# A change to a kernel

A Trainium2 kernel in Tile. Each change is traced through the code before it is run; then its result is given, and at the end why.

## The inputs

From the reference program:

~~~python
D_MODEL = 1024
BATCH = 1
SEQ = 256
DEPTH = 1
N_META = 16
BLOCK_Q = 128
EPS = 1e-6
MLA_HEADS = 8
MLA_Q_RANK = 256
MLA_KV_RANK = 256
MLA_NOPE_DIM = 64
MLA_ROPE_DIM = 32
MLA_V_DIM = 64
MLA_QK_DIM = MLA_NOPE_DIM + MLA_ROPE_DIM
ROPE_THETA = 10000.0
DIFF_HEADS = 4
DIFF_HEAD_DIM = 64
DIFF_V_DIM = 2 * DIFF_HEAD_DIM
DIFF_QK_WIDTH = DIFF_HEADS * 2 * DIFF_HEAD_DIM
DIFF_V_WIDTH = DIFF_HEADS * DIFF_V_DIM
NUM_BUCKETS = 32
MAX_DISTANCE = 128
_S1 = MLA_Q_RANK
_S2 = _S1 + MLA_KV_RANK
_S3 = _S2 + MLA_ROPE_DIM
_S4 = _S3 + DIFF_QK_WIDTH
_S5 = _S4 + DIFF_QK_WIDTH
IN_WIDTH = _S5 + DIFF_V_WIDTH
IN_SPLITS = (_S1, _S2, _S3, _S4, _S5)
MIX_WIDTH = MLA_HEADS * MLA_V_DIM + DIFF_V_WIDTH
PEER_HEADS = 8
PEER_N_KEYS = 128
PEER_N_EXPERTS = PEER_N_KEYS * PEER_N_KEYS
PEER_TOPK = 16
PEER_QUERY_DIM = 256
PEER_SUBKEY_DIM = PEER_QUERY_DIM // 2
PEER_CHUNK = 128
MEM_LEN = 256
HEAD_DIM = 64
CONV_CH = D_MODEL // 4
MOBA_WIDTH = D_MODEL // 2
GLA_WIDTH = D_MODEL // 4
def setup_inputs(seed=0):
    out = dict(first_inputs(seed))
    for name, value in second_inputs(seed + 1).items():
        if name != "x":
            out[name + "_2"] = value
    return out
def setup_inputs(seed=0):
    import zlib
    import numpy as np
    out = dict(_drawn_inputs(seed))
    spreads = {}
    factors = {'mla_q_norm': 5.27,
     'mla_kv_norm': 4.521,
     'mla_qk_norm_q': 5.222,
     'mla_qk_norm_k': 5.171,
     'sc_conv_b_2': 6.914,
     'gla_b_gate_2': 8.0,
     'gla_norm_g_2': 4.787,
     'norm_xattn_g_2': 8.0,
     'norm_mem_g_2': 8.0,
     'ffn_conv_b_2': 27.752,
     'norm_ffn_g_2': 8.0}
    for name, (base, spread) in spreads.items():
        noise = np.random.default_rng([zlib.crc32(name.encode()), seed]).standard_normal(out[name].shape)
        drawn = base * np.exp(spread * noise) if base else spread * noise
        out[name] = __import__('jax').numpy.asarray(drawn.astype(out[name].dtype))
    for name, factor in factors.items():
        out[name] = (out[name] * factor).astype(out[name].dtype)
    return out
~~~

## The kernel

This version passes the check below. Parts that the changes do not touch are left out, as marked.

~~~python
import math
from contextlib import ExitStack
import numpy as np
import concourse.bass as bass
import concourse.tile as tile
from concourse import mybir
F32 = mybir.dt.float32
F32R = mybir.dt.float32r
F16 = mybir.dt.float16
U32 = mybir.dt.uint32
AF = mybir.ActivationFunctionType
OP = mybir.AluOpType
AX = mybir.AxisListType
TABLED = (AF.Exp, AF.Sqrt, AF.Gelu, AF.Silu, AF.Ln)
EPS = 1e-6
P = 128
NM = 16
T = 256
S = NM + T
D = 1024
KD = D // P
NEG = -1e30
FF = 2752
NF = 22
NSLOT = 96
ORDER = "dk dk k k dk k k dk k v k v v dq q q dq q q dq q q dq q q dk dk dk dk q dq dq dq dq"
AREA = {"s1": 16384, "s2": 6656, "s3": 6656}
def _plan():
    g = []
    def add(name, n, first=0):
        g.extend((name, i) for i in range(first, first + n))
    for name, n, first in (("ckv", 2, 0), ("kr", 1, 0), ("cq", 2, 0), ("dk", 2, 0), ("ukn", 1, 0), ("dk", 2, 2),
                           ("uv", 1, 0), ("dq", 1, 0), ("uq", 1, 0), ("dq", 2, 1), ("uq", 1, 1), ("dq", 1, 3),
                           ("dv", 4, 0), ("woa", 4, 0), ("wob", 4, 0), ("wq", 16, 0)):
        add(name, n, first)
    add("u", NSLOT)
    for j in range(0, P - NSLOT, 2):
        add("v", 2, j)
        add("u", 2, NSLOT + j)
    add("v", NSLOT, P - NSLOT)
    for name, n in (("xk", 2), ("glr", 1), ("gk", 1), ("gq", 1), ("mk", 4), ("mq", 4), ("mv", 4), ("gv", 2),
                    ("go", 2), ("cc", 2), ("ch", 2), ("cb", 2), ("wob2", 4), ("woa2", 4), ("xq", 2), ("xv", 2),
                    ("xo", 2)):
        add(name, n)
    for f in range(NF):
        g += [("ua", f), ("ug", f)] + [("dn", f - 1)] * (f > 0)
    g.append(("dn", NF - 1))
    return g
PLAN = _plan()
def _stat(w):
    k, m = w.shape
    b = w.reshape(k // P, P, m // P, P).transpose(2, 0, 1, 3).reshape(-1, 8, P, P)
    return b.transpose(0, 2, 1, 3)
def _mov(w):
    k, n = w.shape
    j = 1024 // n
    return w.reshape(k // (P * j), j, P, n).transpose(0, 2, 1, 3)
_SWAP = np.concatenate([np.arange(16, 32), np.arange(0, 16)])
def _pad_cols(w, n):
    return np.concatenate([w, np.zeros((w.shape[0], n - w.shape[1]), w.dtype)], 1)
def _units(i):
    w = i["w_in"][0]
    uq = i["mla_w_uq"][0].reshape(256, 8, 96)
    ukv = i["mla_w_ukv"][0].reshape(256, 8, 128)
    kr = w[:, 512:544]
    kr = np.concatenate([kr, kr[:, _SWAP]] * 2, 1)
    r = uq[:, :, 64:]
    r = np.concatenate([r, r[:, :, _SWAP]], 2)
    even, odd = np.concatenate([uq[:, :, :64], r], 2), np.concatenate([r, uq[:, :, :64]], 2)
    uq = np.concatenate([(odd if h % 2 else even)[:, h] for h in range(8)], 1)
    wo, wo2 = i["w_out"][0], i["w_out_2"][0]
    wo2 = np.concatenate([wo2[768:], wo2[:256], wo2[256:768]], 0)
    w2 = i["w_in_2"][0]
    kv = i["xattn_wkv_2"][0]
    up = i["ffn_w_up_2"][0]
    dn = i["ffn_w_down_2"][0]
    dn = np.concatenate([dn, np.zeros((NF * P - FF, D), dn.dtype)], 0)
    c = np.ascontiguousarray
    return {
        "dk": _stat(w[:, 1056:1568]), "dq": _stat(w[:, 544:1056]), "dv": np.concatenate([_mov(w[:, 1568:1824]), _mov(w[:, 1824:2080])], 0),
        "ckv": _stat(w[:, 256:512]), "kr": _stat(kr), "cq": _stat(w[:, 0:256]),
        "ukn": _stat(c(ukv[:, :, :64]).reshape(256, 512)), "uv": _mov(c(ukv[:, :, 64:]).reshape(256, 512)),
        "uq": _stat(uq), "woa": _stat(wo[:512]), "wob": _stat(wo[512:]),
        "xk": _stat(kv[:, :256]), "xv": _mov(kv[:, 256:]),
        "wq": _stat(i["peer_w_query"][0]),
        "u": i["peer_u"][0].reshape(P, P, KD, P).transpose(0, 3, 2, 1),
        "v": i["peer_v"][0].reshape(P, P, KD, P),
        "mk": _stat(w2[:, 1280:1792]), "mq": _stat(w2[:, 768:1280]), "mv": _mov(w2[:, 1792:2304]),
        "gq": _stat(w2[:, 2304:2432]), "gk": _stat(w2[:, 2432:2560]), "gv": _mov(w2[:, 2560:2816]),
        "go": _mov(w2[:, 2816:3072]), "glr": _stat(_pad_cols(w2[:, 3072:3088], P)),
        "cb": _stat(w2[:, 0:256]), "cc": _stat(w2[:, 256:512]), "ch": _stat(w2[:, 512:768]),
        "woa2": _stat(wo2[:512]), "wob2": _stat(wo2[512:]), "xq": _stat(i["xattn_wq_2"][0]), "xo": _stat(i["xattn_wo_2"][0]),
        "ua": _stat(_pad_cols(up[:, :FF], NF * P)), "ug": _stat(_pad_cols(up[:, FF:], NF * P)),
        "dn": dn.reshape(NF, P, KD, P),
    }
def _cols(v):
    return np.ascontiguousarray(np.reshape(v, (-1, P)).T)
def _vec_list(i):
    def pad(v):
        return np.concatenate([v, np.zeros(P - v.size, v.dtype)])[:, None]
    def halves(v):
        v = np.asarray(v).reshape(-1, 2, FF)
        z = np.zeros((v.shape[0], 2, NF * P - FF), v.dtype)
        return np.concatenate([_cols(np.concatenate([v, z], 2)[a]) for a in range(v.shape[0])], 1)
    two = lambda v: np.concatenate([v, v])[:, None]
    rope = lambda v: np.concatenate([v[64:], v[64:][_SWAP]] * 2)[:, None]
    rb = np.zeros((P, 4), np.float32)
    rb[:32] = i["rel_bias"]
    wg = np.zeros((P, P), np.float32)
    wg[:16] = i["gla_w_gate_2"][0]
    out = [
        ("attn", _cols(i["attn_norm"][0])), ("ffn", _cols(i["ffn_norm"][0])),
        ("qn", _cols(i["mla_q_norm"][0])), ("kvn", _cols(i["mla_kv_norm"][0])),
        ("gqn", two(i["mla_qk_norm_q"][0][:64])), ("gkn", two(i["mla_qk_norm_k"][0][:64])),
        ("gqr", rope(i["mla_qk_norm_q"][0])), ("gkr", rope(i["mla_qk_norm_k"][0])),
        ("dqn", two(i["diff_q_norm"][0])), ("dkn", two(i["diff_k_norm"][0])),
        ("subln", _cols(i["diff_subln"][0])),
        ("lamq", np.concatenate([pad(i["diff_lambda_q1"][0]), pad(i["diff_lambda_q2"][0])], 1)),
        ("lamk", np.concatenate([pad(i["diff_lambda_k1"][0]), pad(i["diff_lambda_k2"][0])], 1)),
        ("relb", rb), ("mem", _cols(i["norm_mem_g_2"][0])), ("mix", _cols(i["norm_mix_g_2"][0])),
        ("xat", _cols(i["norm_xattn_g_2"][0])), ("ffn2", _cols(i["norm_ffn_g_2"][0])),
        ("fin", _cols(i["final_norm_g_2"])),
        ("scw", np.concatenate([_cols(i["sc_conv_w_2"][0][j]) for j in range(3)], 1)),
        ("scb", _cols(i["sc_conv_b_2"][0])), ("gb", _cols(i["gla_b_gate_2"][0])),
        ("gng", two(i["gla_norm_g_2"][0])), ("wg", wg),
        ("fcw", halves(i["ffn_conv_w_2"][0])), ("fcb", halves(i["ffn_conv_b_2"][0])),
    ]
    return out
VEC = {}
_o = 0
for _n, _w in (("attn", 8), ("ffn", 8), ("qn", 2), ("kvn", 2), ("gqn", 1), ("gkn", 1), ("gqr", 1), ("gkr", 1),
               ("dqn", 1), ("dkn", 1), ("subln", 1), ("lamq", 2), ("lamk", 2), ("relb", 4), ("mem", 8), ("mix", 8),
               ("xat", 8), ("ffn2", 8), ("fin", 8), ("scw", 6), ("scb", 2), ("gb", 1), ("gng", 1), ("wg", P),
               ("fcw", 6 * NF), ("fcb", 2 * NF)):
    VEC[_n] = (_o, _w)
    _o += _w
NVEC = _o
def _bucket(d):
    n = np.maximum(d, 0)
    nf = np.maximum(n, 1).astype(np.float32)
    large = 16 + (np.log(nf / np.float32(16)) / np.float32(math.log(8.0)) * np.float32(16)).astype(np.int32)
    return np.where(n < 16, n, np.minimum(large, 31))
NR = 400
def _consts():
    f = np.float32
    p = np.arange(P)
# ... lines 147 to 149 left out
    c["iota"] = np.tile(p.astype(f), (P, 1))
# ... lines 151 to 169 left out
    e["far"] = np.tile(np.where(d >= 0, 0.0, NEG).astype(f), (P, 1))
# ... lines 171 to 173 left out
CST, EAR = {}, {}
# ... lines 175 to 179 left out
def _feat(x):
    return np.ascontiguousarray(x.T.reshape(KD, P, -1).transpose(1, 0, 2))
# ... lines 182 to 199 left out
    def __init__(self, t, view, box, shape, chain, dt):
        self.t, self.view, self.box, self.shape, self.chain, self.dt = t, view, box, tuple(shape), chain, dt
    def _of(self, view):
        off = view.__array_interface__["data"][0] - self.t.base
        p0, f0 = divmod(off, self.t.free)
        f1 = f0 + 1 + sum((n - 1) * s for n, s in zip(view.shape[1:], view.strides[1:]))
        return (p0, p0 + view.shape[0], f0, f1)
    def __getitem__(self, idx):
        if self.view is not None:
            v = self.view[idx]
            return _Ref(self.t, v, self._of(v), v.shape, self.chain + (("i", idx),), self.dt)
        s = np.broadcast_to(np.zeros(1, np.int8), self.shape)[idx].shape
        return _Ref(self.t, None, self.box, s, self.chain + (("i", idx),), self.dt)
    def bitcast(self, dt):
        return _Ref(self.t, self.view, self.box, self.shape, self.chain + (("b", dt),), dt)
    def to_broadcast(self, shape):
        return _Ref(self.t, None, self.box, shape, self.chain + (("t", tuple(shape)),), self.dt)
    def rearrange(self, pattern, shape, **kw):
        return _Ref(self.t, None, self.box, shape, self.chain + (("r", pattern, kw),), self.dt)
    def via(self, fn, shape):
        return _Ref(self.t, None, self.box, shape, self.chain + (("f", fn),), self.dt)
    def real(self):
        a = self.t.tile
        for c in self.chain:
            if c[0] == "i":
                a = a[c[1]]
            elif c[0] == "b":
                a = a.bitcast(c[1])
            elif c[0] == "f":
                a = c[1](a)
            elif c[0] == "t":
                a = a.to_broadcast(list(c[1]))
            else:
                a = a.rearrange(c[1], **c[2])
        return a
class _Tile(_Ref):
    __slots__ = ("tag", "tile", "uses", "base", "free", "log", "seq", "keep", "name", "last")
    def __init__(self, shape, dt, tag, name):
        keep = np.empty(shape, np.int8)
        self.keep, self.tag, self.name = keep, tag, name
        self.base = keep.__array_interface__["data"][0]
        self.free = int(np.prod(shape[1:]))
        self.tile, self.uses, self.log, self.seq, self.last = None, 0, [], None, None
        _Ref.__init__(self, self, keep, (0, shape[0], 0, self.free), shape, (), dt)
# ... lines 244 to 246 left out
LAG = {"pe": 0.0, "v": 130.0, "s": 143.0, "g": 130.0, "q": 0.0}
class _Engine:
    def __init__(self, flow, name):
        self._flow, self._name = flow, name
    def __getattr__(self, meth):
        return lambda *a, **k: self._flow.op(self._name, meth, a, k)
class Flow:
    def __init__(self, tc, nc):
        self.tc, self.nc = tc, nc
        self.ops, self.tags, self.order = [], {}, {}
        self.bias, self.window, self.psum, self.hold = 0, 60, (), ()
        for n in ("pe", "v", "s", "g", "q"):
            setattr(self, n, _Engine(self, n))
        self.real = {"pe": nc.tensor, "v": nc.vector, "s": nc.scalar, "g": nc.gpsimd, "q": nc.sync}
    def tag(self, tag, pool, bufs):
        self.tags[tag] = (pool, bufs)
        self.order[tag] = []
    def tile(self, shape, dt, tag, name=None):
        t = _Tile(shape, dt, tag, name or tag)
        return t
    def op(self, eng, meth, args, kw):
# ... lines 268 to 276 left out
        ins = [a for a in refs if not any(a is b for b in o.outs)]
        deps = set(h.n for h in self.hold)
        for a in ins:
            self._track(o, a, False, deps)
        for a in o.outs:
            self._track(o, a, True, deps)
# ... lines 283 to 313 left out
        def free(a):
            return int(np.prod(a.shape[1:]))
# ... lines 316 to 358 left out
    def schedule(self):
# ... lines 360 to 384 left out
        def fits(o):
            need = {}
            for t in o.tiles:
                if id(t) not in alive:
                    k = need.get(t.tag, 0)
                    if t.seq != nxt[t.tag] + k or busy[t.tag] + k >= self.tags[t.tag][1]:
                        return False
                    need[t.tag] = k + 1
            return True
        dma_free = 0.0
        while done < len(ops):
            progress = False
            for e in self.real:
                if clock[e] > now or not ready[e]:
# ... lines 399 to 456 left out
                                                    for e, r in ready.items() if r]))
            now = events[0][0]
            while events and events[0][0] <= now:
                _, kind, n = heapq.heappop(events)
                if kind == 0:
                    o = ops[n]
                    done += 1
                    for t in o.tiles:
                        uses[id(t)] -= 1
                        if not uses[id(t)]:
                            busy[t.tag] -= 1
                    for u in users[n]:
                        same = ops[u].eng == o.eng and o.meth != "dma_start"
                        heapq.heappush(events, (now + (LAG[o.eng] if same else 200.0), 1, u))
                elif kind == 1:
                    left[n] -= 1
                    if not left[n]:
                        heapq.heappush(ready[ops[n].eng], (ops[n].prio, n))
        self.span = now
        return result
    def emit(self):
        def real(a):
            return a.real() if isinstance(a, _Ref) else a
        order = self.schedule()
        left = {}
        with self.tc.manual_schedule():
            for o in order:
                for t in o.tiles:
                    if t.tile is None:
                        pool, bufs = self.tags[t.tag]
                        t.tile = pool.tile(list(t.keep.shape), t.dt, name=t.name, tag=t.tag, bufs=bufs)
                f = getattr(self.real[o.eng], o.meth)
                f(*[real(a) for a in o.args], **{k: real(a) for k, a in o.kw.items()})
def build(tc, A, O, stop=None):
    with ExitStack() as ctx:
        _build(tc, tc.nc, ctx, A, O, stop)
def _build(tc, nc, ctx, A, O, stop):
    fl = Flow(tc, nc)
    PE, V, SC, G, Q = fl.pe, fl.v, fl.s, fl.g, fl.q
    def pool(name, **kw):
        return ctx.enter_context(tc.tile_pool(name=name, bufs=1, **kw))
    sb, pp = pool("sb"), pool("pp", space=bass.MemoryType.PSUM)
    dr = pool("dr", space=bass.MemoryType.DRAM)
    for tag, bufs in (("raw", 4), ("wh", 3), ("wl", 3), ("ch", 3), ("cl", 3), ("sm", 20), ("t", 4), ("u", 2), ("hs", 6), ("acc", 2)):
        fl.tag(tag, sb, bufs)
    for tag in ("d", "g", "s", "p"):
        fl.tag(tag, pp, 2)
    fl.psum = ("d", "g", "s", "p")
    fl.tag("dram", dr, 1)
    def one(shape, dt, name):
        fl.tag(name, sb, 1)
        return fl.tile(shape, dt, name)
    vec = one([P, NVEC], F32, "vec")
    cst = one([P, A["cst"].shape[1]], F32, "cst")
    eps = one([P, 2], F32, "eps")
    h1 = one([P, KD, T], F32, "h1")
    ah = one([P, KD, T], F32R, "ah")
    al = one([P, KD, T], F32R, "al")
    for tag in ("s1", "s2", "s3"):
        fl.tag(tag, sb, 1)
    def area(tag, dt=F32):
        t = fl.tile([P, AREA[tag]], dt, tag)
        at = [0]
        def reg(*dims, back=None):
            n = int(np.prod(dims))
            off = at[0] if back is None else back
            assert off + n <= AREA[tag], (tag, off, dims)
            if back is None:
                at[0] += n
            a = t[:, off:off + n]
            return Grid(a, dims) if len(dims) == 2 else a
        reg.at, reg.tile = at, t
        return reg
    class Grid:
        def __init__(self, flat, dims):
            self.flat, self.dims = flat, dims
        def __getitem__(self, idx):
            if not isinstance(idx, tuple):
                idx = (idx,)
            idx = idx + (slice(None),) * (3 - len(idx))
            r, a, b = idx
            n, m = self.dims
            if isinstance(a, int):
                b0, b1, _ = b.indices(m)
                return self.flat[r, a * m + b0:a * m + b1]
            a0, a1, _ = a.indices(n)
            f = self.flat[r, a0 * m:a1 * m]
            f = f.rearrange("p (a b) -> p a b", (f.shape[0], a1 - a0, m), a=a1 - a0)
            return f[:, :, b]
    def v_(name, j=0, n=1, rows=slice(None)):
        o = VEC[name][0] + j
        return vec[rows, o:o + n]
    def c_(name, rows=slice(None)):
        o, n = CST[name]
        return cst[rows, o:o + n]
    ident = c_("ident")
    def sm(n=8):
        return fl.tile([P, 32], F32, "sm")[:, :n]
    def bank(tag, name=None):
        return fl.tile([P, 512], F32, tag, name)
    state = {"i": 0, "by": ("s", "v")}
    def unit(name, hi=None, lo=None):
        hi, lo = hi or state["by"][0], lo or state["by"][1]
        i = state["i"]
        assert PLAN[i][0] == name, (PLAN[i], name)
        state["i"] = i + 1
        raw = fl.tile([P, 8, P], F32, "raw")
        Q.dma_start(raw, A["st"][i])
        wh = fl.tile([P, 8, P], F32R, "wh")
        wl = fl.tile([P, 8, P], F32R, "wl")
        if hi == "s":
            SC.activation(wh, raw, AF.Copy)
        else:
            V.tensor_copy(wh, raw)
        (V if lo == "v" else G).tensor_sub(wl, raw, wh.bitcast(F32))
        return wh, wl
    def mm3(out, lh, ll, rh, rl, start, stop, **kw):
        PE.matmul(out, lh, rh, start=start, stop=False, **kw)
        PE.matmul(out, lh, rl, start=False, stop=False, **kw)
        PE.matmul(out, ll, rh, start=False, stop=stop, **kw)
    def stat8(o, w, xh, xl, cols):
        wh, wl = w
        for k in range(8):
            mm3(o, wh[:, k], wl[:, k], xh[:, k, cols], xl[:, k, cols], k == 0, k == 7)
    def dense(name, xh, xl, cols, n, tag="d"):
        o = bank(tag, name)[:, :n]
        stat8(o, unit(name), xh, xl, cols)
        return o
    def split(src, hi, lo):
        o = SC.activation(hi, src, AF.Copy)
        V.tensor_sub(lo, src, hi.bitcast(F32))
        return o
    def inv_sqrt(out, acc, scale, e):
        o = SC.activation(out, acc, AF.Sqrt, scale=scale, bias=e)
        V.reciprocal(out, out)
        return o
    def mov(w, n):
        return [a.rearrange("p (k a) c -> p k (a c)", (P, 1024 // n, n), k=1024 // n) for a in w]
    TT = [slice(0, P), slice(P, 2 * P)]
    ALL, XS = slice(0, S), slice(NM, S)
    VC = [slice(0, P), slice(NM, NM + P), slice(NM + P, S)]
    E1, E96 = eps[:, 0:1], eps[:, 1:2]
    KT = [(0, NM), (NM, NM + P), (NM + P, S)]
    QT = [(0, P), (P, 2 * P)]
    def square(src, n, scale=1.0):
        q = fl.tile([P, S], F32, "t")[:, :n]
        SC.activation(q, src, AF.Square, scale=scale)
        return q
    def spread(r, c0, cs, toks, wide=False, tag="g"):
        o = bank(tag)
        for c, (lo, hi) in enumerate(toks):
            n, j = hi - lo, c0 + cs * c
            a = r[:n, j:j + P] if wide else r[:n, j:j + 1].to_broadcast([n, P])
            PE.transpose(o[:, lo:hi], a, c_("ident", slice(0, n))[:, :n])
        return o
    def total(o, sqs, vc):
        for c, sl in enumerate(vc):
            for j, q in enumerate(sqs):
                PE.matmul(o[:, c:c + 1], q[:, sl], c_("one"), start=j == 0, stop=j == len(sqs) - 1)
    def squares(x, n, parts, step, early=None):
        acc = None
        for k in range(0, parts, step):
            q = fl.tile([P, 2 * S], F32, "u")[:, :step * n]
            SC.activation(q.rearrange("p (a b) -> p a b", (P, step, n), a=step), x[:, k:k + step], AF.Square)
            if k + step >= parts and early is not None:
                SC.activation(early, q[:, 0:1], AF.Sqrt)
            if acc is not None:
                V.tensor_add(acc, acc, q)
            else:
                acc = q
        return [acc[:, j * n:(j + 1) * n] for j in range(step)]
    def tok_norm(x, rows=True):
        o = bank("g")
        r = sm(8)
        sq = squares(x, T, KD, 2, r[:, 2:3])
        total(o, sq, TT)
        inv_sqrt(r[:, 0:2], o[:, 0:2], 1.0 / D, E1)
        return r, spread(r, 0, 1, QT)[:, :T] if rows else None
    def gained(x, gain, hi, lo):
        SC.activation(hi, x, AF.Copy, scale=gain)
        V.scalar_tensor_tensor(lo, x, gain, hi.bitcast(F32), op0=OP.mult, op1=OP.subtract)
    r1, r2, r3 = area("s1"), area("s2"), area("s3", F32R)
    x = r1(KD, S)
    SC.dma_start(vec[:, 0:8], A["vec"][:, 0:8])
    for k in range(0, KD, 2):
        (SC if k % 4 else Q).dma_start(x[:, k:k + 2], A["xt"][:, k:k + 2])
        if k == 0:
            pre = [unit("ckv", "v")]
    tmp = r2(4416)
    mask = r2(S)
    ear = tmp[:, 0:EAR["mask"][0]]
    def e_(name, rows=slice(None)):
        o, n = EAR[name]
        return ear[rows, o:o + n]
    V.memset(eps[:, 0:1], EPS)
    V.memset(eps[:, 1:2], 96 * EPS)
    nh, nl = r3(KD, S), r3(KD, S)
    ckh, ckl, cqh, cql = r3(2, S), r3(2, S), r3(2, T), r3(2, T)
    mq = r1(8, T, back=0)
    old = r1.at[0]
    mk = r1(8, S)
    dk, dq, dv, mv = r1(4, S), r1(4, T), r1(3, 512), r1(3, 512)
    ckv, cq = r1(2, S), r1(2, T)
    tb, tbr = r1(4, S), Grid(tmp[:, 2944:2944 + 4 * S], (4, S))
    kr, krt, tk, rs = (r1(S) for j in range(4))
    tq = [r1(T) for j in range(2)]
    oo, om = r1(2, 512), r1(2, 512)
    rb, wide = r2(NR), r2(1536)
    for k in range(KD):
        gained(x[:, k], v_("attn", k), nh[:, k], nl[:, k])
    Q.dma_start(vec[:, 8:], A["vec"][:, 8:])
    state["by"] = ("v", "g")
    Q.dma_start(cst, A["cst"])
    pre.append(unit("ckv"))
    Q.dma_start(ear, A["ear"][:, 0:EAR["mask"][0]])
    Q.dma_start(mask, A["ear"][:, EAR["mask"][0]:])
    oc = [bank("d")[:, :S] for j in range(2)]
    for j in range(2):
        stat8(oc[j], pre[j], nh, nl, ALL)
        V.tensor_copy(ckv[:, j], oc[j])
    o = bank("g")
    total(o, squares(x, S, KD, 2), VC)
    r = sm(12)
    rx, em = r[:, 0:3], r[:, 3:6]
    V.tensor_scalar(r[:, 6:9], o[:, 0:3], 1.0 / D, EPS, op0=OP.mult, op1=OP.add)
    V.tensor_scalar(em, r[:, 6:9], EPS, None, op0=OP.mult)
    SC.activation(r[:, 9:12], r[:, 6:9], AF.Sqrt)
    V.reciprocal(rx, r[:, 9:12])
    SC.activation(rs, spread(rx, 0, 1, KT)[:, :S], AF.Copy)
    def inv_rms(acc, m, n, scale, em):
        t = sm(32)[:, :m * n]
        a3, t3 = (a.rearrange("p (c h) -> p c h", (P, m, n), c=m) for a in (acc[:, :m * n], t))
        e3 = em.rearrange("p (c h) -> p c h", (P, m, 1), h=1).to_broadcast([P, m, n])
        V.scalar_tensor_tensor(t3, a3, scale, e3, op0=OP.mult, op1=OP.add)
        SC.activation(t, t, AF.Sqrt)
        V.reciprocal(t, t)
        return t
    def by_head(a, n, m):
        return a.rearrange("p (c f) -> p c f", (P, n, m), c=n)
    V.tensor_scalar(tk, e_("cs"), v_("gkr"), None, op0=OP.mult)
    for half in range(2):
        a, b = slice(64 * half, 64 * half + 64), slice(64 - 64 * half, 128 - 64 * half)
        V.memset(tq[half][a], 1.0)
        V.tensor_scalar(tq[half][b], e_("cs", b)[:, XS], v_("gqr", 0, 1, b), None, op0=OP.mult)
    gd = sm(8)
    V.tensor_mul(gd[:, 0:1], v_("dqn"), v_("dkn"))
    V.tensor_mul(gd[:, 1:2], v_("gqn"), v_("gkn"))
    V.tensor_scalar(gd[:, 2:3], v_("subln"), 0.8, None, op0=OP.mult)
    def latent(x, n, gain, vc, toks, em, hi, lo):
        acc = bank("g")
        total(acc, squares(x, n, 2, 1), vc)
        r = inv_rms(acc, len(vc), 1, 1.0 / 256, em)
        rep = spread(r, 0, 1, toks)
        for j in range(2):
            V.scalar_tensor_tensor(x[:, j], x[:, j], v_(gain, j), rep[:, :n], op0=OP.mult, op1=OP.mult)
            split(x[:, j], hi[:, j], lo[:, j])
    latent(ckv, S, "kvn", VC, KT, em, ckh, ckl)
    V.tensor_mul(krt, dense("kr", nh, nl, ALL, S), rs)
    krs = square(krt, S)
    V.tensor_mul(krt, krt, tk)
    pk = bank("s")[:, :S]
    PE.matmul(pk, e_("fold"), krt, start=True, stop=True)
    SC.activation(kr, pk, AF.Copy)
    pk = bank("p")
    for c, sl in enumerate(VC):
        PE.matmul(pk[:, c:c + 1], krs[:, sl], c_("indk"), start=c == 0, stop=c == 2, skip_group_check=True)
    ek = sm(8)
    V.tensor_scalar(ek[:, 0:3], pk[:, 0:3], 1.0 / 96, EPS, op0=OP.mult, op1=OP.add)
    for j in range(4):
        V.tensor_copy(mk[64:128, 2 * j], kr[64:128])
        V.tensor_copy(mk[0:64, 2 * j + 1], kr[0:64])
    for j in range(2):
        V.tensor_copy(cq[:, j], dense("cq", nh, nl, XS, T))
    latent(cq, T, "qn", TT, QT, em[:, 1:3], cqh, cql)
    pb = bank("s")
    PE.matmul(pb[:4, :NR], v_("relb", 0, 4, slice(0, 32)), e_("hot", slice(0, 32)), start=True, stop=True)
    V.tensor_tensor(rb[:4], pb[:4, :NR], e_("far", slice(0, 4)), op=OP.add)
    drb = fl.tile([4, NR], F32, "dram")
    SC.dma_start(drb, rb[:4])
    SC.dma_start(tbr[:, :], drb.via(lambda a: bass.AP(tensor=a.tensor, offset=a.offset,
                                                      ap=[[1, P], [NR, 4], [1, S]]), (P, 4, S)))
    for j in range(4):
        pf = bank("p")[:, :S]
        PE.matmul(pf, e_("flip"), tbr[:, j], start=True, stop=True)
        SC.activation(tb[:, j], pf, AF.Copy)
    def pair_norm(name, dst, gain, cols, n, vc, toks, em):
        m = 8 * len(vc)
        acc, w = fl.tile([P, 32], F32, "acc"), wide[:, :64 * m]
        a3 = acc[:, :m].rearrange("p (c h) -> p c h", (P, len(vc), 8), c=len(vc))
        for j in range(4):
            b = bank("d", name)
            o = b[:, :n]
            stat8(o, unit(name), nh, nl, cols)
            SC.activation(dst[:, j], o, AF.Copy, scale=gain)
            q = square(o, n)
            for c, sl in enumerate(vc):
                PE.matmul(b[:, 400 + 2 * c:402 + 2 * c], q[:, sl], c_("ind"), start=True, stop=True)
            V.tensor_copy(a3[:, :, 2 * j:2 * j + 2], by_head(b[:, 400:400 + 2 * len(vc)], len(vc), 2))
            yield
        r = inv_rms(acc, len(vc), 8, 1.0 / 64, em)
        V.tensor_copy(w.rearrange("p (a b) -> p a b", (P, m, 64), a=m),
                      r.rearrange("p (a b) -> p a b", (P, m, 1), b=1).to_broadcast([P, m, 64]))
        for j in range(4):
            rep = spread(w, 128 * j, 512, toks, True, "d")
            V.tensor_mul(dst[:, j], dst[:, j], rep[:, :n])
            yield
    def keys():
        wh, wl = unit("ukn")
        acc = bank("g")
        for j in range(4):
            o = bank("d")[:, :S]
            for k in range(2):
                mm3(o, wh[:, 2 * j + k], wl[:, 2 * j + k], ckh[:, k], ckl[:, k], k == 0, k == 1)
            SC.activation(mk[0:64, 2 * j], o[0:64], AF.Copy, scale=gd[0:64, 1:2])
            V.tensor_scalar(mk[64:128, 2 * j + 1], o[64:128], gd[64:128, 1:2], None, op0=OP.mult)
            q = square(o, S)
            for c, sl in enumerate(VC):
                PE.matmul(acc[:, 8 * c + 2 * j:8 * c + 2 * j + 2], q[:, sl], c_("ind"),
                          start=j == 0 and c == 0, stop=j == 3 and c == 2, skip_group_check=True)
            yield
        r = inv_rms(acc, 3, 8, 1.0 / 96, ek[:, 0:3])
        for h in range(8):
            rep = spread(r, h, 8, KT)
            V.tensor_mul(mk[:, h], mk[:, h], rep[:, :S])
            if h % 4 == 3:
                yield
    def values():
        wh, wl = mov(unit("uv"), 512)
        for c in range(3):
            o = bank("d")
            for k in range(2):
                mm3(o, ckh[:, k, VC[c]], ckl[:, k, VC[c]], wh[:, k], wl[:, k], k == 0, k == 1)
            SC.activation(mv[:, c], o, AF.Copy)
            yield
    mr = sm(32)
    def queries():
        acc = bank("g")
        for h in range(8):
            if h % 4 == 0:
                wh, wl = unit("uq")
            o = bank("d")[:, :T]
            for k in range(2):
                mm3(o, wh[:, 2 * (h % 4) + k], wl[:, 2 * (h % 4) + k], cqh[:, k], cql[:, k], k == 0, k == 1)
            V.tensor_mul(mq[:, h], o, tq[h % 2])
            q = square(o, T)
# ... lines 802 to 807 left out
        yield
    parts = {"dk": pair_norm("dk", dk, gd[:, 0:1], ALL, S, VC, KT, em),
             "dq": pair_norm("dq", dq, 0.125, XS, T, TT, QT, em[:, 1:3]), "k": keys(), "v": values(), "q": queries()}
    for name in ORDER.split():
# ... lines 812 to 820 left out
    NB = [NM + P, S]
    def soft(e, s, bias, scale, m, acc):
        V.tensor_tensor_reduce(out=e, in0=s, in1=bias, op0=OP.add, op1=OP.min, scale=scale, scalar=3e38, accum_out=m)
        SC.activation(e, e, AF.Exp, scale=-1.0, bias=m, accum_out=acc)
    def weigh(b, at, n, a0, a1, v, cols, w):
        pts, pms = w[:, 416:800], w[:, 800:1056]
        pt = bank("p")
# ... lines 828 to 831 left out
        PE.transpose(b[:NM, P:2 * P], a1[:, 0:NM], ident)
        SC.activation(pts, pt[:, :3 * P], AF.Copy)
        V.tensor_copy(pms[:NM], b[:NM, :2 * P])
        for c in range(2):
            o = b[:, at + c * n:at + (c + 1) * n]
            PE.matmul(o, pms[:NM, TT[c]], v[:NM, 0, cols], start=True, stop=False)
            for m in range(c + 1):
                PE.matmul(o, pts[:, (c + m) * P:(c + m + 1) * P], v[:, 1 + m, cols], start=False, stop=m == c)
    def mla_head(hd):
        w = tmp[:, 1056 * (hd % 4):1056 * (hd % 4) + 1056]
        s, st = bank("s"), fl.tile([P, 16], F32, "hs")
# ... lines 843 to 855 left out
    def mla_out(j):
        b = bank("g")
        for c in range(2):
            PE.transpose(b[:, TT[c]], om[:, c, P * j:P * j + P], ident)
        split(b[:, :T], ah[:, j], al[:, j])
    ds = sm(32)
    def diff_head(hd):
        w = tmp[:, 1472 * (hd % 3):1472 * (hd % 3) + 1472]
        st = fl.tile([P, 16], F32, "hs")
# ... lines 865 to 903 left out
    def dv_half(n):
        ba, bb = bank("d"), bank("d")
        o = [bb[:, 0:T], ba[:, 0:T], ba[:, T:2 * T]]
        for u in range(2):
            wh, wl = mov(unit("dv"), T)
            for c in range(3):
                for k in range(4):
                    kk = 4 * u + k
                    mm3(o[c], nh[:, kk, VC[c]], nl[:, kk, VC[c]], wh[:, k], wl[:, k], kk == 0 and c < 2,
                        kk == 7 and c != 1, skip_group_check=True)
        for c in range(3):
            SC.activation(dv[:, c, T * n:T * n + T], o[c], AF.Copy, scale=rx[:, c:c + 1])
    state["by"] = ("s", "v")
    for hd in range(8):
# ... lines 918 to 925 left out
    for k in range(0, KD, 4):
        Q.dma_start(h1[:, k:k + 4], A["xt"][:, k:k + 4, XS])
    def half_dense(name, xh, xl, k0):
        for u in range(4):
            wh, wl = unit(name)
            for i in range(2):
                o = bank("d")[:, :T]
                for k in range(4):
                    mm3(o, wh[:, 4 * i + k], wl[:, 4 * i + k], xh[:, k0 + k], xl[:, k0 + k], k == 0, k == 3)
                V.tensor_add(h1[:, 2 * u + i], h1[:, 2 * u + i], o)
    half_dense("woa", ah, al, 0)
    half_dense("wob", ah, al, 4)
    def finish(src):
        for k in range(0, KD, 2):
            Q.dma_start(O["o"][:, k:k + 2], src[:, k:k + 2])
        fl.emit()
# ... lines 942 to 962 left out
    def slots(j, n=1):
        j %= NSLOT
        t, j = (p1, j) if j < 64 else (p3, j - 64) if j < 90 else (p2, j - 90)
        return t.tile[:, j * T:(j + n) * T]
    OH = 6 * T
    ROUTE = one([P, 4, T], F16, "route")
# ... lines 969 to 971 left out
    for g in range(16):
        o = dense("wq", ah, al, slice(0, T), T)
        qt = fl.tile([P, S], F32, "t")[:, :T]
        SC.activation(qt, o, AF.Copy)
        if g % 4 == 0:
            ps_s = [bank("s") for _ in range(2)]
        for c in range(2):
            PE.matmul(ps_s[c][:, (g % 4) * P:(g % 4 + 1) * P], qt[:, TT[c]], skt[:, g], start=True, stop=True)
        if g % 4 == 3:
            for c in range(2):
                SC.activation(s_[c].flat[:, (g - 3) * P:(g + 1) * P], ps_s[c], AF.Copy, scale=rc[:, c:c + 1])
    for k in range(KD):
        split(xn[:, k], ah[:, k], al[:, k])
    def top16(src, val, idx):
        V.max(out=val[:, 0:8], in_=src)
        V.max_index(out=idx[:, 0:8], in_max=val[:, 0:8], in_values=src)
        V.match_replace(out=src, in_to_replace=val[:, 0:8], in_values=src, imm_value=-3.3e38)
        V.max(out=val[:, 8:16], in_=src)
        V.max_index(out=idx[:, 8:16], in_max=val[:, 8:16], in_values=src)
    def four(a, n, b, m, k):
        return a.rearrange("p (a b c) -> p a b c", (P, n, b, m), a=n, b=b)
# ... lines 993 to 1031 left out
        V.reduce_sum(out=z[:, 0:16], in_=wv, axis=AX.X)
# ... lines 1033 to 1047 left out
    def gates(chunk):
        for b in range(NB16):
# ... lines 1050 to 1054 left out
            def row(j, n):
                return ROUTE[:, j:j + 1, ts].to_broadcast([P, n, 16])
# ... lines 1057 to 1062 left out
            for half in range(2):
                o = bank("g")
                for i in range(8):
                    t = 8 * half + i
                    g = o[:, 64 * i:64 * i + 64]
                    PE.matmul(g, o2[:, :, t], hh[:, :, t], start=True, stop=False)
                    PE.matmul(g, o2[:, :, t], hl[:, :, t], start=False, stop=True)
                t0 = 16 * b + 8 * half
                parts = [(0, 64, 0)] if chunk == 0 else [(64, 26, 0), (90, 6, 26), (96, 32, 32)]
# ... lines 1072 to 1077 left out
    def memory():
        o = bank("g")
        for i in range(4):
            m = fl.tile([P, 2 * S], F32, "u")[:, :2 * T].rearrange("p (k c) -> p k c", (P, 2, T), k=2)
# ... lines 1082 to 1092 left out
        rep = fl.tile([P, S], F32, "t")[:, :T]
        SC.activation(rep, spread(r, 0, 1, QT)[:, :T], AF.Copy)
        return r, rep
    hu = {}
    def u_unit(j, lo="v"):
        if j % 2 == 0:
            hu[0] = bank("d")
        o = hu[0][:, (j % 2) * T:(j % 2 + 1) * T]
        stat8(o, unit("u", lo=lo), ah, al, slice(0, T))
        if j % 2 == 1:
            SC.activation(slots(j - 1, 2), hu[0], AF.Gelu)
    acc = []
    def v_unit(j, lo="v"):
        if j == 0:
            acc.extend(bank(tag, "acc") for tag in "sspp")
        a = slots(j)
        ch, cl = fl.tile([P, T], F32R, "ch"), fl.tile([P, T], F32R, "cl")
        split(a, ch, cl)
        wh, wl = unit("v", lo=lo)
        for d in range(8):
            o = acc[d // 2][:, (d % 2) * T:(d % 2 + 1) * T]
            PE.matmul(o, wh[:, d], ch, start=j == 0 and d % 2 == 0, stop=False, skip_group_check=True)
            PE.matmul(o, wh[:, d], cl, start=False, stop=False, skip_group_check=True)
            PE.matmul(o, wl[:, d], ch, start=False, stop=j == P - 1 and d % 2 == 1, skip_group_check=True)
    class Side:
        def __init__(self, gen):
            self.gen, self.left, self.live = gen, 0.0, True
        def step(self, us):
            self.left += us
            while self.live and self.left > 0:
                c = next(self.gen, None)
                if c is None:
                    self.live = False
                else:
                    self.left -= c
        def drain(self):
            self.step(1e9)
# ... lines 1130 to 1159 left out
    r1, r3 = area("s1"), area("s3", F32R)
    xh, xl, xoh, xol = r3(KD, T), r3(KD, T), r3(2, T), r3(2, T)
    tmp = r1(4096)
    mq, mk, mv2 = r1(4, T), r1(4, T), r1(2, 512)
# ... lines 1164 to 1175 left out
    FULL = slice(0, T)
# ... lines 1177 to 1185 left out
    rc, rep = tok_norm(h1)
    SC.activation(rsb, rep, AF.Copy)
    V.memset(ones64, 1.0)
    pair = [None]
# ... lines 1190 to 1196 left out
        SC.activation(w1_, w1_, AF.Exp, scale=-1.0)
        SC.activation(w1_, w1_, AF.Ln, bias=1.0)
        V.scalar_tensor_tensor(la, la, 0.0, w1_, op0=OP.min, op1=OP.subtract)
# ... lines 1200 to 1208 left out
        SC.activation(qd, cs_, AF.Exp, scale=1.0 / 16)
        V.tensor_mul(qd, qd, gq)
        SC.activation(kd, cs_, AF.Exp, scale=-1.0 / 16)
# ... lines 1212 to 1216 left out
    def by_token(name, n, units):
        o = [bank("d")[:, :n] for _ in range(2)]
        j = 1024 // n
        for u in range(units):
            wh, wl = mov(unit(name), n)
            for c in range(2):
                for k in range(j):
                    kk = j * u + k
                    mm3(o[c], ah[:, kk, TT[c]], al[:, kk, TT[c]], wh[:, k], wl[:, k], kk == 0, kk == 7)
        return o
    def gla_scores():
# ... lines 1228 to 1251 left out
    def gla_out():
        p = bank("g")
        for c in range(2):
            for h in range(4):
                PE.matmul(p[:, T * c + 64 * h:T * c + 64 * h + 64], at_[:, 512 * c + P * h:512 * c + P * h + P],
                          gv[:, c, 64 * h:64 * h + 64], start=c == 0 and h == 0, stop=False, skip_group_check=True)
            for n in range(max(1, 2 * c), 2 * c + 2):
                rows = slice(64 * (n % 2), 64 * (n % 2) + 64)
                PE.matmul(p[rows, T * c:T * c + T], qd[:, 64 * n:64 * n + 64], sst[:, n - 1],
                          start=False, stop=n == 3, skip_group_check=True)
        sq = fl.tile([P, 2 * S], F32, "u")[:, :512]
        SC.activation(sq, p, AF.Square)
        z = sm(16)
        V.reduce_sum(out=z[:, 0:8], in_=by_head(sq, 8, 64), axis=AX.X)
        inv_sqrt(z[:, 8:16], z[:, 0:8], 1.0 / 64, E1)
        zb = z[:, 8:16].rearrange("p (c f) -> p c f", (P, 8, 1), f=1).to_broadcast([P, 8, 64])
        V.tensor_tensor(by_head(og.flat, 8, 64), by_head(p, 8, 64), zb, op=OP.mult)
# ... lines 1269 to 1273 left out
        for j in range(2):
            gained(b[:, T * j:T * j + T], v_("gng"), xh[:, j], xl[:, j])
    def conv():
        for j in range(2):
            V.tensor_mul(cc[:, j], dense("cc", ah, al, FULL, T), rsb)
        for j in range(2):
            V.tensor_mul(cu[:, j], dense("ch", ah, al, FULL, T), rsb)
            V.tensor_mul(cu[:, j], cu[:, j], cc[:, j])
            V.tensor_scalar(ca[:, j], cu[:, j], v_("scw", 4 + j), v_("scb", j), op0=OP.mult, op1=OP.add)
            V.scalar_tensor_tensor(ca[:, j, 1:], cu[:, j, :T - 1], v_("scw", 2 + j), ca[:, j, 1:], op0=OP.mult, op1=OP.add)
            V.scalar_tensor_tensor(ca[:, j, 2:], cu[:, j, :T - 2], v_("scw", j), ca[:, j, 2:], op0=OP.mult, op1=OP.add)
        for j in range(2):
            V.tensor_mul(cu[:, j], dense("cb", ah, al, FULL, T), rsb)
            V.tensor_mul(cu[:, j], cu[:, j], ca[:, j])
            split(cu[:, j], xh[:, 2 + j], xl[:, 2 + j])
    def moba_head(hd):
        j, rows = hd // 2, slice(64 * (hd % 2), 64 * (hd % 2) + 64)
        w = tmp[:, 768 * (hd % 4):768 * (hd % 4) + 768]
        pts = w[:, 384:768]
        s, pt, st = bank("s"), bank("p"), fl.tile([P, 16], F32, "hs")
        for q in range(2):
# ... lines 1295 to 1300 left out
            for m in range(q + 1):
                at = P * (q + m)
                PE.transpose(pt[:, at:at + P], e[:, m * P:(m + 1) * P], ident)
        SC.activation(pts, pt[:, :384], AF.Copy)
        if hd % 2 == 0:
            pair[0] = bank("g")[:, :T]
        v = slice(64 * hd, 64 * hd + 64)
        PE.matmul(pair[0][rows], mv2[:, 0, v], pts[:, :T], start=True, stop=False, skip_group_check=True)
        PE.matmul(pair[0][rows, P:], mv2[:, 1, v], pts[:, T:], start=False, stop=True, skip_group_check=True)
    gla_gate()
    gla_keys()
# ... lines 1312 to 1317 left out
    for c in range(2):
        SC.activation(mv2[:, c], o[c], AF.Copy, scale=rc[:, c:c + 1])
    for hd in range(8):
        moba_head(hd)
        if hd % 2:
            split(pair[0], xh[:, 4 + hd // 2], xl[:, 4 + hd // 2])
    o = by_token("gv", 256, 2)
    for c in range(2):
        SC.activation(gv[:, c], o[c], AF.Copy, scale=rc[:, c:c + 1])
    gla_scores()
    o = by_token("go", 256, 2)
# ... lines 1329 to 1331 left out
    conv()
    half_dense("wob2", xh, xl, 4)
    half_dense("woa2", xh, xl, 0)
    if stop == "x1":
        return finish(h1)
    xq = mq
    for k in range(KD):
        gained(h1[:, k], v_("xat", k), ah[:, k], al[:, k])
    rc, _ = tok_norm(h1, False)
    nrc = sm(2)
    V.tensor_scalar(nrc, rc[:, 0:2], -1.0, None, op0=OP.mult)
    for j in range(2):
        SC.activation(xq[:, j], dense("xq", ah, al, FULL, T), AF.Copy, scale=-0.125)
    def xattn_head(hd):
        j, rows = hd // 2, slice(64 * (hd % 2), 64 * (hd % 2) + 64)
        s, pt, st = bank("s"), bank("p"), fl.tile([P, 16], F32, "hs")
# ... lines 1348 to 1359 left out
        pts = w[:, 512:1024]
        SC.activation(pts, pt, AF.Copy)
        if hd % 2 == 0:
            pair[0] = bank("g")[:, :T]
# ... lines 1364 to 1366 left out
    for u in range(2):
        wh, wl = mov(unit("xv"), T)
        for c in range(2):
            for k in range(4):
                kk = 4 * u + k
                mm3(o[c], mh[:, kk, TT[c]], ml[:, kk, TT[c]], wh[:, k], wl[:, k], kk == 0, kk == 7)
    for c in range(2):
        V.tensor_scalar(xv[:, c], o[c], rx[:, c:c + 1], None, op0=OP.mult)
# ... lines 1375 to 1380 left out
    for u in range(2):
        wh, wl = unit("xo")
        for i in range(4):
            o = bank("d")[:, :T]
            for k in range(2):
                mm3(o, wh[:, 2 * i + k], wl[:, 2 * i + k], xoh[:, k], xol[:, k], k == 0, k == 1)
            V.tensor_add(h1[:, 4 * u + i], h1[:, 4 * u + i], o)
    if stop == "x2":
# ... lines 1389 to 1391 left out
    rc, rep = tok_norm(h1)
    SC.activation(rsb, rep, AF.Copy)
    facc = [bank(tag, "facc") for tag in "sspp"]
    def up(name, f, dst, j, tag):
        o = fl.tile([P, S], F32, "t")[:, :T]
        V.tensor_mul(o, dense(name, ah, al, FULL, T, tag), rsb)
        SC.activation(dst, o, AF.Copy, scale=v_("fcw", 4 * NF + j))
        V.scalar_tensor_tensor(dst[:, 1:], o[:, :T - 1], v_("fcw", 2 * NF + j), dst[:, 1:], op0=OP.mult, op1=OP.add)
        V.scalar_tensor_tensor(dst[:, 2:], o[:, :T - 2], v_("fcw", j), dst[:, 2:], op0=OP.mult, op1=OP.add)
    pend = []
    def down(f, ch, cl):
        wh, wl = unit("dn")
        for d in range(8):
            o = facc[d // 2][:, (d % 2) * T:(d % 2 + 1) * T]
            PE.matmul(o, wh[:, d], ch, start=f == 0 and d % 2 == 0, stop=False, skip_group_check=True)
            PE.matmul(o, wh[:, d], cl, start=False, stop=False, skip_group_check=True)
            PE.matmul(o, wl[:, d], ch, start=False, stop=f == NF - 1 and d % 2 == 1, skip_group_check=True)
    for f in range(NF):
        w = tmp[:, 768 * (f % 4):768 * (f % 4) + 768]
# ... lines 1411 to 1414 left out
        SC.activation(sg, fa, AF.Silu, bias=v_("fcb", f))
        V.scalar_tensor_tensor(sg, fg, v_("fcb", NF + f), sg, op0=OP.add, op1=OP.mult)
        ch, cl = fl.tile([P, T], F32R, "ch"), fl.tile([P, T], F32R, "cl")
        last = split(sg, ch, cl)
        if pend:
            down(*pend.pop())
        pend.append((f, ch, cl))
    down(*pend.pop())
    r = sm(8)
    fl.hold = (last,)
    SC.activation(r[:, 2:3], c_("one"), AF.Sqrt)
    fl.hold = ()
    q4 = [r.flat[:, 512 * j:512 * j + 512] for r in (mq, mk) for j in range(2)]
    for i in range(4):
# ... lines 1429 to 1439 left out
    for k in range(KD):
        fl.hold = (root if k > 4 else last,)
        SC.activation(h1[:, k], h1[:, k], AF.Copy, scale=v_("fin", k))
    fl.hold = ()
    for k in range(0, KD, 2):
        V.tensor_tensor(h1[:, k:k + 2], h1[:, k:k + 2], rep, op=OP.mult)
    finish(h1)
_SHAPES = (("st", (len(PLAN), P, 8, P)), ("xt", (P, KD, S)), ("mt", (P, KD, T)), ("sk", (P, 16, P)), ("vec", (P, NVEC)),
           ("cst", (P, sum(n for _, n in CST.values()))), ("ear", (P, sum(n for _, n in EAR.values()))))
def kernel(**inputs):
    import concourse.bacc as bacc
    from concourse.bass_utils import run_bass_kernel_spmd
    arrays = {n: np.ascontiguousarray(a) for n, a in pack({k: np.asarray(v) for k, v in inputs.items()}).items()}
    nc = bacc.Bacc("TRN2", target_bir_lowering=False, num_devices=1)
    ins = {n: nc.dram_tensor(n, s, F32, kind="ExternalInput").ap() for n, s in _SHAPES}
    outs = {"o": nc.dram_tensor("o", (P, KD, T), F32, kind="ExternalOutput").ap()}
    with tile.TileContext(nc) as tc:
        build(tc, ins, outs)
    r = run_bass_kernel_spmd(nc, [arrays], core_ids=[0])
    o = r.results[0]["o"]
    return np.ascontiguousarray(o.transpose(2, 1, 0).reshape(1, T, D))
~~~

## The check

Each version is built for the chip and then run in the instruction-level simulator with its race detector on. The run must end, and the outputs must be finite and agree with the reference within bounds. A version can fail by a data race, a semaphore race, a deadlock, NaN or inf, wrong values, a read of memory that it has not written, or a refusal by the build. The simulator fills memory that was never written with NaN and refuses most reads of bytes that still belong to an earlier tile. Tile gives a tile its slot at its first write; tiles of one tag take their slots in the order in which the code first writes them, while other ready work may be reordered; a deadlock over slots is found when the kernel is built.

## Change 1, to the kernel above

~~~diff
--- before.py
+++ after.py
@@ -23,6 +23,7 @@
 FF = 2752
 NF = 22
 NSLOT = 96
+WARM = 20
 ORDER = "dk dk k k dk k k dk k v k v v dq q q dq q q dq q q dq q q dk dk dk dk q dq dq dq dq"
 AREA = {"s1": 16384, "s2": 6656, "s3": 6656}
 def _plan():
@@ -574,8 +575,15 @@
         PE.matmul(out, lh, rh, start=start, stop=False, **kw)
         PE.matmul(out, lh, rl, start=False, stop=False, **kw)
         PE.matmul(out, ll, rh, start=False, stop=stop, **kw)
-    def stat8(o, w, xh, xl, cols):
+    def stat8(o, w, xh, xl, cols, late=False):
         wh, wl = w
+        if late:
+            for k in range(8):
+                PE.matmul(o, wh[:, k], xh[:, k, cols], start=k == 0, stop=False)
+                PE.matmul(o, wh[:, k], xl[:, k, cols], start=False, stop=False)
+            for k in range(8):
+                PE.matmul(o, wl[:, k], xh[:, k, cols], start=False, stop=k == 7)
+            return
         for k in range(8):
             mm3(o, wh[:, k], wl[:, k], xh[:, k, cols], xl[:, k, cols], k == 0, k == 7)
     def dense(name, xh, xl, cols, n, tag="d"):
@@ -641,7 +649,7 @@
     for k in range(0, KD, 2):
         (SC if k % 4 else Q).dma_start(x[:, k:k + 2], A["xt"][:, k:k + 2])
         if k == 0:
-            pre = [unit("ckv", "v")]
+            pre = [unit("ckv", "v", "g")]
     tmp = r2(4416)
     mask = r2(S)
     ear = tmp[:, 0:EAR["mask"][0]]
@@ -650,6 +658,12 @@
         return ear[rows, o:o + n]
     V.memset(eps[:, 0:1], EPS)
     V.memset(eps[:, 1:2], 96 * EPS)
+    SC.activation(eps[:, 0:1], eps[:, 0:1], AF.Copy)
+    zero = fl.tile([P, T], F32R, "ch")
+    V.memset(zero, 0.0)
+    warm = bank("p")[:, :T]
+    for j in range(WARM):
+        PE.matmul(warm, zero[:, :P], zero, start=True, stop=True)
     nh, nl = r3(KD, S), r3(KD, S)
     ckh, ckl, cqh, cql = r3(2, S), r3(2, S), r3(2, T), r3(2, T)
     mq = r1(8, T, back=0)
@@ -672,8 +686,9 @@
     Q.dma_start(mask, A["ear"][:, EAR["mask"][0]:])
     oc = [bank("d")[:, :S] for j in range(2)]
     for j in range(2):
-        stat8(oc[j], pre[j], nh, nl, ALL)
+        stat8(oc[j], pre[j], nh, nl, ALL, True)
         V.tensor_copy(ckv[:, j], oc[j])
+    fl.hold = (PE.matmul(warm[:, 0:1], nh[:, 7, :P], nl[:, 7, 0:1], start=True, stop=True),) if 0 else ()
     o = bank("g")
     total(o, squares(x, S, KD, 2), VC)
     r = sm(12)
~~~

### Trace

**Step 1. The diff in order.**
- `WARM = 20` is a new constant.
- `stat8` gains `late`, which moves the eight `wl` products after the sixteen `wh` products. It touches one tag "d" bank.
- The first `unit("ckv", "v")` becomes `unit("ckv", "v", "g")`, so the `wl` subtraction moves to GpSimd.
- A ScalarE Copy of `eps[:, 0:1]` onto itself is added. So are a tag "ch" tile `zero` [128, 256] F32R with a memset, a tag "p" bank `warm`, and 20 matmuls.
- Both calls on `oc` pass `True`.
- A `fl.hold = (...) if 0 else ()` line is added.

**Step 2. `stat8` with `late`.** Is the accumulation group still well formed?
- Trip k=0 issues `PE.matmul(o, wh[:, 0], xh[:, 0, cols], start=True, stop=False)`, then the `xl` product with start False.
- k=4 adds two products. k=7 adds two more, both with `stop=False`.
- The second loop adds `wl[:, k]` times `xh` for k=0..7, and only k=7 has `stop=k == 7` true.

This makes 24 matmuls, the same set that `mm3` makes over eight trips, with one start at the front and one stop at the end. The output is 272 fp32, or 1088 bytes, inside one 2 KiB bank. The Trainium skill's PSUM page says the first matmul of a group clears the written bits over its bank and later ones accumulate. `oc[0]` and `oc[1]` are two tiles of tag "d", which has 2 slots, so their groups do not share a bank. Only the fp32 summation order differs. The `return` prevents the old loop from running as well.

**Step 3. Reads in `stat8`.** Does any matmul read `nh`, `nl`, `wh` or `wl` before it is written? `gained(x[:, k], v_("attn", k), nh[:, k], nl[:, k])` runs for all k before the calls. `pre` holds the unit pairs, and the second, `pre.append(unit("ckv"))`, is also earlier. Two weight pairs are live against `("wh", 3)` and `("wl", 3)`. V's `tensor_copy(ckv[:, j], oc[j])` follows each group and reads its bank, so it depends on the last matmul. The body of `_track` is left out, but these refs have the same kinds of boxes as before.

**Step 4. `unit("ckv", "v", "g")`.** The function runs `hi, lo = hi or state["by"][0], lo or state["by"][1]`. Here hi="v" gives `V.tensor_copy(wh, raw)`, and lo="g" gives `G.tensor_sub(wl, raw, wh.bitcast(F32))`. Is the GpSimd form legal? Its operands are all SBUF, since `raw`, `wh` and `wl` come from pool `sb`, so the ban on GpSimd reaching PSUM is not met. The second "ckv" unit takes this same pair of engines from `state["by"] = ("v", "g")`, with the same shapes and dtypes. V to G is a cross-engine dependency on `wh`, expressed by the read of `wh`. GpSimd may wait for the port shared with VectorE, which costs time only.

**Step 5. The `eps` copy.** V writes column 0 with EPS, V writes column 1 with 96·EPS, then ScalarE reads and writes column 0. Could a later reader get stale bytes? `E1` is a ref on `eps[:, 0:1]`, used by later `inv_sqrt` calls, which have the Copy as their last writer on that box. Output and input are two separate `_Ref` objects, so the filter `any(a is b for b in o.outs)` leaves the input in `ins`, and the read of V's memset is tracked. Column 1 has a disjoint box. Copying fp32 to fp32 keeps the value 1e-6.

**Step 6. `zero`.** The tile is [128, 256] F32R under tag "ch", the shape and dtype that `v_unit` and `down` use, so slot size does not grow. All 256 columns are written by `V.memset(zero, 0.0)` before any matmul reads `zero[:, :P]` or `zero`, so no NaN fill is read. Tag "ch" has three slots, and the tile's last use is the twentieth warm matmul.

Is a memset into F32R accepted, and is its result a valid F32R matmul operand? The output is declared F32R and 0.0 is exact in any rounding. Some other F32R operands here come from writes by Copy, `tensor_copy` and `tensor_sub` into F32R tiles. The Trainium skill does not say whether the builder accepts this dtype for a memset. No printed line refuses it; this is the remaining uncertainty.

**Step 7. `warm`.** `bank("p")[:, :T]` is 256 fp32, 1024 bytes of one bank. Trips j=0, j=10 and j=19 all issue the same matmul: stationary 128×128, moving 128×256, `start=True, stop=True`. Each overwrites zeros. They are on one engine, and the PSUM page says matmul writes land in issue order, without row tiles here, so rewriting one bank is ordered. Nothing reads `warm`.

Does it strand a slot? In `schedule`, a tile's slot count drops when `uses` reaches zero, and these uses end at matmul 20. Tag "p" has two slots. Later "p" tiles, first `pk` for `krs`, then the `pf` banks, come after it in sequence. The matmuls wait only on the memset, which waits on nothing later, so no cycle forms. Reuse of the bank begins with a start matmul: `start=c == 0` for `pk`, whose only columns 0 to 2 are read, and `start=True` for `pf`. For `pk`, c=0 clears the bits over the whole bank, so columns 1 and 2 overwrite.

**Step 8. The `fl.hold` line.** Does Python evaluate the matmul? In `X if 0 else ()` the first branch is not evaluated, so no instruction is recorded and `fl.hold = ()`. The initial value in `Flow.__init__` is also `()`, so later deps are unchanged.

**Step 9. Weighing.** Indices, slots, group flags and initialisation all close. The riskiest new access is the warm matmuls' read of `zero`, closed for initialisation and value by `V.memset(zero, 0.0)` over the full tile. A build refusal of an F32R memset is possible, though unsupported by any printed line. The forecast is that the version passes.

Verdict before the run: it passes the check (chance of passing: 75 in 100).

### Result

The version was refused by the build.

~~~text
AssertionError: memset: ap has dtype dt.float32r, which MEMSET cannot write (the compiler back end fails NEFF generation with NCC_IXCG864, an ISA check); memset a float32 bitcast of the access pattern instead, ap.bitcast(dt.float32), which fills it with the constant's float32 bits (a float32r matmul truncates the low 12 mantissa bits of whatever the tile holds)
  line 493, in build: _build(tc, tc.nc, ctx, A, O, stop)
  line 1461, in _build: finish(h1)
  line 956, in finish: fl.emit()
  line 490, in emit: f(*[real(a) for a in o.args], **{k: real(a) for k, a in o.kw.items()})
~~~

## Trying a fix

Step 6 left open whether a memset into F32R is accepted; the message says MEMSET cannot write dt.float32r. The tile is `zero`, written by the added `V.memset(zero, 0.0)`. The repair has to write it as float32, whose bits for 0.0 remain zero when the matmul truncates 12.

~~~diff
--- before.py
+++ after.py
@@ -661,5 +661,5 @@
     SC.activation(eps[:, 0:1], eps[:, 0:1], AF.Copy)
     zero = fl.tile([P, T], F32R, "ch")
-    V.memset(zero, 0.0)
+    V.memset(zero.bitcast(F32), 0.0)
     warm = bank("p")[:, :T]
     for j in range(WARM):
~~~

The memset now receives a float32 access pattern, the form that the message names. `bitcast` keeps the tile and its box, so all 256 columns are still written before the 20 matmuls, and the dependency is kept. The emission stopped at this instruction, so a later refusal could still be hidden. The GpSimd subtraction and the `late` group repeat accepted forms, and the slots of tags ch and p are unchanged, so a pass is likely. Chance of passing: 90 in 100.

The patched version passed the check.

The run confirms that the float32 `bitcast` of `zero` is accepted and that the emission behind it, with the rest of change 1, passes the check; it was not run on a chip. The patch cures the fault for the check: the same bytes are filled, on the same engine, and nothing of the change is given up. No other printed memset is shown writing F32R.

## Why change 1 failed

What decides the case is the dtype of the access pattern that the memset receives, not the bytes or the constant. The rule comes from the message, an ISA check of the compiler back end. `V.memset` only records an operation in `Flow`, so the refusal appears only when `emit`, reached through `finish(h1)`, makes the real instruction.

On a chip. The build refuses this version, so no program exists and nothing reaches a chip.

The trace in hindsight. Step 6 went wrong. It asked "Is a memset into F32R accepted", saw that the answer was unknown, and then treated the lack of a printed refusal as enough to forecast a pass. Its supporting comparison was also weak: "Copy, `tensor_copy` and `tensor_sub` into F32R tiles" are other instructions and say nothing about which dtypes MEMSET writes.

The printed code held a warning. Three of the kernel's other printed memsets, `V.memset(eps[:, 0:1], EPS)`, `V.memset(eps[:, 1:2], 96 * EPS)` and `V.memset(tq[half][a], 1.0)`, write F32 storage: `eps` is declared F32 and `r1` is `area("s1")` with the default `dt=F32`. The fourth, `V.memset(ones64, 1.0)`, writes a tile whose declaration is left out. The new line was thus the only memset that the printed code shows writing F32R, a pair of instruction and dtype without a printed precedent. The exact rule is not in the code; it takes knowledge of the builder.

Step 9 called the refusal "unsupported by any printed line" and closed the read of `zero` with the very line that fails. Its judgement of the slots and group flags agrees with the run of the patched version, in which that line alone differs.

To carry over. When a change adds a memset, check the dtype of its access pattern: it must not be float32r, even though other instructions in the kernel write float32r tiles directly; the cure that the message names is a `bitcast` to float32.
